# A change to a kernel

A Trainium2 kernel in raw Bass. Each change is traced through the code before it is run; then its result is given, and at the end why.

## The inputs

From the reference program:

~~~python
D_MODEL = 1024
BATCH = 1
SEQ = 1024
DEPTH = 1
D_MIX = D_MODEL
D_HGRN = D_MIX // 2
D_CONV = D_MIX - D_HGRN
HGRN_HEAD_DIM = 128
HGRN_HEADS = D_HGRN // HGRN_HEAD_DIM
CHUNK = 64
CONV_WIDTH = 31
CONV_PAD = CONV_WIDTH // 2
N_IN = 5 * D_HGRN + 2 * D_CONV
PEER_HEADS = 8
PEER_KEYS = 128
PEER_EXPERTS = PEER_KEYS * PEER_KEYS
PEER_TOPK = 16
PEER_DKEY = 256
PEER_HALF = PEER_DKEY // 2
PEER_BLOCK = 128
EPS = 1e-6
kernel_name = 'hgrn2_conformer_peer_hybrid_encoder'
_drawn_inputs = setup_inputs
def setup_inputs(seed: int = 0) -> dict:
    key = jax.random.key(seed)
    ks = jax.random.split(key, 24)
    nrm = jax.random.normal
    f32 = jnp.float32
    Dm = D_MODEL
    return {
        'x': nrm(ks[0], (BATCH, SEQ, Dm), f32),
        'c': nrm(ks[1], (BATCH, Dm), f32),
        'ada_w': nrm(ks[2], (DEPTH, Dm, 6 * Dm), f32) * (0.5 * Dm ** -0.5),
        'ada_b': nrm(ks[3], (DEPTH, 6 * Dm), f32) * 0.02,
        'norm_mix_g': 1.0 + 0.05 * nrm(ks[4], (DEPTH, Dm), f32),
        'w_in': nrm(ks[5], (DEPTH, Dm, N_IN), f32) * Dm ** -0.5,
        'lb_gamma_fwd': 0.1 * nrm(ks[6], (DEPTH + 1, D_HGRN), f32),
        'lb_gamma_bwd': 0.1 * nrm(ks[7], (DEPTH + 1, D_HGRN), f32),
        'hgrn_norm_g': 1.0 + 0.05 * nrm(ks[8], (DEPTH, D_HGRN), f32),
        'conv_w': nrm(ks[9], (DEPTH, CONV_WIDTH, D_CONV), f32) * CONV_WIDTH ** -0.5,
        'conv_b': 0.02 * nrm(ks[10], (DEPTH, D_CONV), f32),
        'conv_ln_g': 1.0 + 0.05 * nrm(ks[11], (DEPTH, D_CONV), f32),
        'conv_ln_b': 0.02 * nrm(ks[12], (DEPTH, D_CONV), f32),
        'w_out': nrm(ks[13], (DEPTH, D_MIX, Dm), f32) * D_MIX ** -0.5,
        'norm_ffn_g': 1.0 + 0.05 * nrm(ks[14], (DEPTH, Dm), f32),
        'peer_wq': nrm(ks[15], (DEPTH, Dm, PEER_HEADS * PEER_DKEY), f32) * Dm ** -0.5,
        'peer_keys1': nrm(ks[16], (DEPTH, PEER_KEYS, PEER_HALF), f32) * PEER_HALF ** -0.5,
        'peer_keys2': nrm(ks[17], (DEPTH, PEER_KEYS, PEER_HALF), f32) * PEER_HALF ** -0.5,
        'peer_u': nrm(ks[18], (DEPTH, PEER_EXPERTS, Dm), f32) * Dm ** -0.5,
        'peer_v': nrm(ks[19], (DEPTH, PEER_EXPERTS, Dm), f32),
        'final_ada_w': nrm(ks[20], (Dm, 2 * Dm), f32) * (0.5 * Dm ** -0.5),
        'final_ada_b': 0.02 * nrm(ks[21], (2 * Dm,), f32),
        'final_norm_g': 1.0 + 0.05 * nrm(ks[22], (Dm,), f32),
    }
def setup_inputs(seed=0):
    import zlib
    import numpy as np
    out = dict(_drawn_inputs(seed))
    spreads = {}
    factors = {'norm_mix_g': 2.798,
     'lb_gamma_fwd': 8.0,
     'lb_gamma_bwd': 8.0,
     'hgrn_norm_g': 3.813,
     'conv_b': 16.163,
     'conv_ln_g': 11.946,
     'conv_ln_b': 29.683,
     'norm_ffn_g': 3.073}
    for name, (base, spread) in spreads.items():
        noise = np.random.default_rng([zlib.crc32(name.encode()), seed]).standard_normal(out[name].shape)
        drawn = base * np.exp(spread * noise) if base else spread * noise
        out[name] = __import__('jax').numpy.asarray(drawn.astype(out[name].dtype))
    for name, factor in factors.items():
        out[name] = (out[name] * factor).astype(out[name].dtype)
    return out
~~~

## The kernel

This version passes the check below. Parts that the changes do not touch are left out, as marked.

~~~python
from contextlib import ExitStack
import numpy as np
import concourse.bass as bass
from concourse import mybir
F32 = mybir.dt.float32
BF16 = mybir.dt.bfloat16
F32R = mybir.dt.float32r
U32 = mybir.dt.uint32
I32 = mybir.dt.int32
ALU = mybir.AluOpType
ACT = mybir.ActivationFunctionType
AX = mybir.AxisListType
P = 128
T = 1024
D = 1024
DC = D // P
HALF = 512
HEADS = 4
CHUNK = 64
# ... lines 20 to 22 left out
CONV_C = 4
# ... lines 24 to 29 left out
NT = len(TILES)
ADA_AT = 2
EARLY_TAPS = 7
PE_TAPS = 6
# ... lines 34 to 40 left out
WT = 32
EPS = 1e-6
LOWEST = -3.0e38
COL = {}
_at = 0
for _name, _n in (("mod_b", 64), ("g_mix", 8), ("g_ffn", 8), ("g_fin", 8), ("c", 8), ("g_hgrn", 4),
                  ("conv_b", 4), ("ln_g", 4), ("ln_b", 4), ("gam_f", 8), ("gam_b", 8),
                  ("conv_w", 4 * CONV_W)):
    COL[_name] = (_at, _at + _n)
    _at += _n
NCOL = _at
KB = 1024
BASE = 16512
R0 = BASE
F0 = BASE + 128 * KB
C0 = F0 + 72 * KB
CB = 7 * KB
class Mem:
    pass
def two(ap):
    return ap.rearrange("p (h t) -> p h t", h=2)
def rev(ap, back):
    return ap[:, ::-1] if back else ap
def by_half(ap):
# ... lines 65 to 82 stand in the diff
            pool.memset(m.mask[:, :, :], 1)
            pool.drain()
            pool.affine_select(out=m.ident[:, :], in_=m.ident[:, :], compare_op=ALU.not_equal, fill=1.0,
                               base=0, pattern=[[-1, P]], channel_multiplier=1)
            for back in range(2):
# ... lines 88 to 167 stand in the diff
                pool.tensor_tensor(flat[0], raw[:, n, :], flat[1].bitcast(F32), ALU.subtract).then_inc(w_split, 1)
            pool.wait_ge(first_hi, 1)
# ... lines 170 to 196 stand in the diff
            pe.wait_ge(w_split, 2)
            for k in range(DC):
                pe.wait_ge(lo_ready, k + 1)
                for s in range(2):
                    project(pe, ps[s], m.w_hi[s], m.w_lo[s], m.hn_hi, m.hn_lo, (k,))
            pe.drain()
# ... lines 203 to 208 stand in the diff
            dve.drain()
            for d in range(2):
# ... lines 211 to 220 stand in the diff
            dve.drain()
            dve.reciprocal(lbt[:, 2:4, :], lbt[:, 0:2, :])
            dve.drain()
            for d in range(2):
# ... lines 225 to 233 stand in the diff
            dve.drain()
            dve.scalar_tensor_tensor(m.mods[:, 1, :], m.mods[:, 1, :], 1.0, col("g_mix"), ALU.add, ALU.mult)
            dve.drain()
            def remainder(k):
                dve.wait_ge(hi_ready, k + 1)
                dve.tensor_tensor(m.hn_lo[:, :, k, :], two(x[:, k, :]), m.hn_hi[:, :, k, :].bitcast(F32), ALU.subtract)\
                   .then_inc(lo_ready, 1)
# ... lines 241 to 250 stand in the diff
    def __init__(self, m, sem, name, raw):
        self.raw = raw
        self.hi, self.lo = m.w_hi, m.w_lo
        self.arrived = [sem(f"{name}_arrived{s}") for s in range(2)]
        self.rounded, self.split, self.used = sem(f"{name}_rounded"), sem(f"{name}_split"), sem(f"{name}_used")
    def begin(self, pe):
        for s in range(2):
            pe.sem_inc(self.arrived[s], 16)
        for count, start in ((self.rounded, 2), (self.split, 4), (self.used, 2)):
            pe.sem_inc(count, start)
    def load(self, sp, pair, s, src):
        sp.wait_ge(self.split, pair * 2 + s + 1)
        sp.dma_start(self.raw[s][:, :, :], src).then_inc(self.arrived[s], 16)
    def round(self, act, pair, s):
        act.wait_ge(self.arrived[s], pair * 16 + 16)
        act.wait_ge(self.used, pair * 2 + s + 1)
        act.activation(self.hi[s][:, :, :], self.raw[s][:, :, :], ACT.Copy).then_inc(self.rounded, 1)
    def remainder(self, pool, pair, s):
        pool.wait_ge(self.rounded, pair * 2 + s + 1)
        pool.tensor_tensor(self.lo[s][:, :, :], self.raw[s][:, :, :], self.hi[s][:, :, :].bitcast(F32),
                           ALU.subtract).then_inc(self.split, 1)
    def ready(self, pe, pair, s):
        pe.wait_ge(self.split, pair * 2 + s + 3)
def project(pe, out, w_hi, w_lo, x_hi, x_lo, ks=range(DC), halves=range(2), first=0, last=DC - 1):
    for k in ks:
        for h in halves:
            c = slice(h * HALF, (h + 1) * HALF)
            pe.matmul(out[:, c], w_hi[:, k, :], x_hi[:, h, k, :], start=(k == first), stop=False)
            pe.matmul(out[:, c], w_hi[:, k, :], x_lo[:, h, k, :], start=False, stop=False)
        for h in halves:
            c = slice(h * HALF, (h + 1) * HALF)
            mm = pe.matmul(out[:, c], w_lo[:, k, :], x_hi[:, h, k, :], start=False, stop=(k == last))
    return mm
def head_inputs(m):
    h, W = Mem(), 4 * KB
    h.low = [m.at(f"head_low{d}", [P, T], F32, F0 + W * d) for d in range(2)]
    h.kk = [m.at(f"head_k{d}", [P, T], F32, F0 + W * (2 + d)) for d in range(2)]
    h.q = [m.at(f"head_q{s}", [P, T], F32, F0 + W * (4, 16)[s]) for s in range(2)]
    h.vT, h.o = (m.at(f"head_{n}", [P, T], F32, F0 + W * k) for n, k in (("vT", 5), ("o", 17)))
    h.qe, h.ku, h.qr, h.kr = ([m.at(f"head_{n}{d}", [P, T], F32, F0 + W * (8 + k + 4 * d)) for d in range(2)]
                              for k, n in enumerate(("qe", "ku", "qr", "kr")))
    h.reset = m.at("head_reset", [P, T], F32, R0 + 124 * KB)
    return h
def scan_of(m, dve, d):
    low = m.head.low[d]
    b = low[:, :].rearrange("p (n c) -> p n c", c=CHUNK)
    mid, last = (CHUNK // 2 - 1, CHUNK - 1) if d == 0 else (CHUNK // 2, 0)
    spread = lambda i: b[:, :, i:i + 1].broadcast_to([P, NCH, CHUNK])
    chunks = lambda ap: ap.rearrange("p (n c) -> p n c", c=CHUNK)
    dve.tensor_tensor_scan(rev(low[:, :], d), m.head.reset[:, :], rev(low[:, :], d), 0.0, ALU.mult, ALU.add)
# ... lines 301 to 304 left out
def front(nc, m, io, sem):
    at, col = m.at, m.col
# ... lines 307 to 321 left out
    ada = at("s2_ada", [P, 6, D], F32, f[8])
# ... lines 323 to 325 left out
    sq = at("s3_sq", [P, T], F32, e + 24 * KB)
# ... lines 327 to 331 left out
    ctx = ExitStack()
    with ctx:
        w = Weights(m, sem, "s2w", m.front_raw)
        ps = m.ps
# ... lines 336 to 341 left out
        ada_in = [sem(f"s2_ada_in{s}") for s in range(6)]
        ada_used, mod_ready, mod_taken, zeroed = sem("s2_adau"), sem("s2_mod"), sem("s2_modt"), sem("s2_zeroed")
        row_ready, row_taken, reset_ready = sem("s2_row_r"), sem("s2_row_t"), sem("s2_reset")
# ... lines 345 to 359 left out
        o_ready, o_copied, sq_ready = sem("s3_o_r"), sem("s3_o_c"), sem("s3_sq_r")
        mix_hi, lo_pool, lo_dve, mixed = sem("s3_mix_hi"), sem("s3_lo_pool"), sem("s3_lo_dve"), sem("s3_mixed")
        mix_in = [sem(f"s3_mix_in{i}") for i in range(2 * HEADS - 1)]
# ... lines 363 to 365 left out
        block = ctx.enter_context(nc.Block())
# ... lines 367 to 370 left out
        def place(part, d, odd, i):
            first = odd if d == 0 else 1 - odd
# ... lines 373 to 377 left out
        raw = [at(f"s3_mix{i}", [P, T], F32, f[n]) for i, n in enumerate((0, 1, 2, 3, 4, 5, 9))]
# ... lines 379 to 391 left out
        def _(sp):
            for n in range(2, NT):
                k = n - ADA_AT
                if 0 <= k < DC:
                    if k:
                        sp.wait_ge(ada_used, k)
                    for s in range(6):
                        sp.dma_start(ada[:, s, :], io["ada"][2 + s][:, k, :]).then_inc(ada_in[s], 16)
                src = io["w_in"][n + 2] if n + 2 < NT else io["w_out"][n + 2 - NT]
                wait_split(sp, n)
                sp.dma_start(w.raw[n % 2][:, :, :], src).then_inc(w.arrived[n % 2], 16)
            sp.wait_ge(conv_stored, 16 * CONV_C)
            for b in range(2):
                sp.wait_ge(pm_ready[b], 8 * (HEADS - 1) + 4)
                sp.wait_ge(qe_ready[b], HEADS)
            for i, k in enumerate(FROM_DRAM):
                if k < HEADS:
                    sp.wait_ge(stored, 16 * (k + 1))
                sp.dma_start(raw[i][:, :], m.mix[k]).then_inc(mix_in[i], 16)
            sp.dma_start(next_w[0][:, :, :], io["w_out"][2]).then_inc(second_in, 16)
            sp.wait_ge(o_ready, HEADS)
            for i in range(2):
                sp.dma_start(next_x[:, i, :], io["xT"][i]).then_inc(next_in, 16)
            sp.dma_start(next_w[1][:, :, :], io["w_out"][3]).then_inc(next_in, 16)
            sp.wait_ge(next_in, 48)
        @block.gpsimd
        def _(pool):
            w.remainder(pool, 1, 1)
            pool.memset(hd.reset[:, :], 1.0)
            pool.drain()
            pool.memset(hd.reset[:, 0::CHUNK], 0.0)
            pool.drain().then_inc(reset_ready, 1)
            for n in range(16, 20):
                w.remainder(pool, n // 2, n % 2)
            pool.wait_ge(conv_done, CONV_C)
            for d in range(2):
                pool.memset(st[d][:, :, :], 0.0)
            pool.drain().then_inc(st_zero, 1)
            pool.wait_ge(conv_stored, 16 * CONV_C)
            for d in range(2):
                pool.memset(state[d][:, 0, :], 0.0)
            pool.drain().then_inc(state_zero, 1)
            for n in range(20, NT + 2):
                w.remainder(pool, n // 2, n % 2)
            for i, k in enumerate(FROM_DRAM):
                if i % 2 == 0:
                    pool.wait_ge(mix_hi, i + 1)
                    pool.tensor_tensor(m.hn_lo[:, :, k, :], two(raw[i][:, :]), m.hn_hi[:, :, k, :].bitcast(F32),
                                       ALU.subtract).then_inc(lo_pool, 1)
            pool.wait_ge(second_hi, 1)
            pool.tensor_tensor(m.second[1][:, :, :], next_w[0][:, :, :], m.second[0][:, :, :].bitcast(F32), ALU.subtract)
        @block.tensor
        def _(pe):
# ... lines 445 to 460 left out
            def ada_rows(k):
                for s in range(6):
                    pe.wait_ge(ada_in[s], 16 * (k + 1))
# ... lines 464 to 467 left out
                for v in range(2):
                    for h in range(2):
                        part = 32 * (2 * v + h)
# ... lines 471 to 473 left out
            def columns():
                pe.wait_ge(row_taken, 1)
# ... lines 476 to 479 left out
                pe.drain().then_inc(mod_ready, 1)
# ... lines 481 to 486 left out
            def recurrence(h, before, inside):
# ... lines 488 to 503 left out
                def scores(out, j, d, half):
                    c = (4 * half + j) * P
                    for quad in range(4):
                        rows, t0, t1 = allowed(quad, d)
# ... lines 508 to 525 left out
                for part in range(4):
                    for odd in range(2):
                        def products(out, j):
                            d = j // 2
                            n, c = place(part, d, odd, j % 2)
                            rows = slice(odd * CHUNK, (odd + 1) * CHUNK)
# ... lines 532 to 545 left out
            def sums(h):
                pe.wait_ge(sq_ready, h + 1)
                for b in range(2):
                    mm = pe.matmul(po[:, b * HALF:(b + 1) * HALF], m.ones[:, :], sq[:, b * HALF:(b + 1) * HALF],
                                   start=True, stop=True)
                mm.then_inc(sums_ready, 1)
# ... lines 552 to 566 left out
            pe.wait_ge(zeroed, 1)
            for n in range(2, 16):
                project_part(n, range(DC))
                if 0 <= n - ADA_AT < DC:
                    ada_rows(n - ADA_AT)
                    if n - ADA_AT == DC - 1:
                        pe.drain().then_inc(row_ready, 1)
# ... lines 574 to 617 left out
        def _(act):
            def round_tile(n):
                w.round(act, n // 2, n % 2)
            def sigmoid(c):
# ... lines 622 to 624 left out
                act.activation(sig[:, :], ps[0][:, :], ACT.Sigmoid).then_inc(sig_ready, 1)
                act.drain().then_inc(evac, 1)
            def linear(c):
                act.wait_ge(w.used, tile_of("glu", c) + 3)
                act.wait_ge(glu_done, c)
                act.activation(abuf[:, :], ps[1][:, :], ACT.Copy).then_inc(a_ready, 1)
# ... lines 631 to 675 left out
            def take_rows():
                act.wait_ge(row_ready, 1)
                act.activation(rows4[:, :], po[:, :], ACT.Copy)
                act.activation(rows2[:, :], pv[:, 0:HALF], ACT.Copy)
                act.drain().then_inc(row_taken, 1)
            def power(h, d):
                act.wait_ge(prep[d], h + 1)
                last = CHUNK - 1 if d == 0 else 0
                act.activation(ku[d][:, :], ku[d][:, :], ACT.Exp).then_inc(ku_power[d], 1)
# ... lines 685 to 694 left out
            def root_of(h):
# ... lines 696 to 698 left out
                act.activation(r[:, :], po[:, :], ACT.Ln, scale=1.0 / P, bias=m.eps[:, 0:1]).then_inc(sums_taken, 1)
# ... lines 700 to 702 left out
            def square_of(h):
                act.wait_ge(o_copied, h + 1)
                act.activation(sq[:, :], o[:, :], ACT.Square)
                act.drain().then_inc(sq_ready, 1)
            def logs(h):
                for d in range(2):
                    act.activation(low[d][:, :], low[d][:, :], ACT.Ln, scale=m.omlb[:, d, h:h + 1],
                                   bias=m.lb[:, d, h:h + 1])
# ... lines 711 to 730 left out
            def conv_norm():
                for c in range(CONV_C):
# ... lines 733 to 735 left out
                    act.activation(conv_sq[c % 2][:, :], acc[:, c, :], ACT.Square).then_inc(conv_sq_ready, 1)
                act.wait_ge(var_ready, 1)
                act.activation(r[:, :], pv[:, :], ACT.Ln, scale=1.0 / DCONV, bias=m.eps[:, 0:1]).then_inc(var_taken, 1)
                act.drain()
                act.activation(r[:, :], r[:, :], ACT.Exp, scale=-0.5).then_inc(conv_root, 1)
            def conv_out():
                for c in range(CONV_C):
                    act.wait_ge(xr, c + 1)
                    lg, lb = COL["ln_g"][0] + c, COL["ln_b"][0] + c
                    act.activation(acc[:, c, :], acc[:, c, :], ACT.Silu, scale=m.cols[:, lg:lg + 1],
                                   bias=m.cols[:, lb:lb + 1])
                    act.drain()
                    act.dma_start(m.mix[HEADS + c], acc[:, c, :]).then_inc(conv_stored, 16)
# ... lines 749 to 776 left out
            act.wait_ge(mod_ready, 1)
# ... lines 778 to 840 left out
            for i, k in enumerate(FROM_DRAM):
                act.wait_ge(mix_in[i], 16)
                act.activation(m.hn_hi[:, :, k, :], two(raw[i][:, :]), ACT.Copy).then_inc(mix_hi, 1)
            square_of(3)
            act.wait_ge(second_in, 16)
            act.activation(m.second[0][:, :, :], next_w[0][:, :, :], ACT.Copy).then_inc(second_hi, 1)
            root_of(3)
            act.wait_ge(done, HEADS)
            act.activation(m.hn_hi[:, :, HEADS - 1, :], two(o[:, :]), ACT.Copy).then_inc(mix_hi, 1)
            act.wait_ge(stored, 16 * (HEADS - 1))
        @block.vector
        def _(dve):
            cw = m.cols[:, COL["conv_w"][0]:COL["conv_w"][1]].rearrange("p (c k) -> p c k", c=CONV_C)
            bias = m.cols[:, COL["conv_b"][0]:COL["conv_b"][1]]
# ... lines 855 to 860 left out
            def scale(h):
# ... lines 862 to 874 left out
            def gated(c):
# ... lines 876 to 878 left out
                src = abuf if c else ps[1]
                dve.tensor_tensor(hp[:, PAD:PAD + T], src[:, :], sig[:, :], ALU.mult).then_inc(glu_done, 1)
                dve.drain()
            def remainder(n):
                dve.wait_ge(w.rounded, n + 1)
                dve.tensor_tensor(w.lo[n % 2][:, :, :], w.raw[n % 2][:, :, :], w.hi[n % 2][:, :, :].bitcast(F32),
                                  ALU.subtract).then_inc(split_dve, 1)
            def taps(c, ks):
                first = PE_TAPS if c == CONV_C - 1 else 0
# ... lines 888 to 943 left out
            for h in range(HEADS):
                for d in range(2):
                    for half in range(2):
                        dve.wait_ge(pm_ready[half], 8 * h + 3 + d)
                        for quad in range(4):
                            rows, t0, t1 = allowed(quad, d)
# ... lines 950 to 994 left out
def step4(nc, m, io, sem):
    at = m.at
    h1 = at("s4_h1", [P, 2, DC, HALF], F32, F0)
    x = m.next_x[:, :, :].rearrange("p a (h t) -> p (a h) t", h=2)
    sq = at("s4_sq", [P, 4, HALF], F32, F0 + 56 * KB)
    y = at("s4_y", [P, DC, HALF], F32, R0 + 32 * KB)
    r = m.r = at("s4_r", [P, 2, HALF], F32, F0 + 68 * KB)
    sq_sum = at("s4_sq_sum", [P, 2, HALF], F32, F0 + 36 * KB)
# ... lines 1003 to 1007 left out
    ctx = ExitStack()
    with ctx:
        ps = m.ps
        m.pu = m.hold.enter_context(nc.psum_tensor("s4_pu", [P, 2, HALF], F32))
        ps_q = [m.pu[:, s, :] for s in range(2)]
        ps_ss = ctx.enter_context(nc.psum_tensor("s4_ss", [P, 2, HALF], F32))
        x_in = [sem(f"s4_x_in{s}") for s in range(4)]
        w_in = [sem(f"s4_w_in{s}") for s in range(2)]
        rounded, split = sem("s4_rounded"), sem("s4_split")
        summed, h1_ready, sq_ready, sq_used, sq_summed = (sem(f"s4_{n}") for n in ("sum", "h1r", "sqr", "squ", "sqs"))
        ss_ready, root = [sem(f"s4_ss_r{h}") for h in range(2)], sem("s4_root")
        xn_ready, y_hi, y_lo, stored = (sem(f"s4_{n}") for n in ("xn", "yhi", "ylo", "st"))
        block = ctx.enter_context(nc.Block())
        def parts(j):
            return (out_hi[j], out_lo[j]) if j < 5 else (m.w_hi[j - 5], m.w_lo[j - 5])
        def raw(j):
            return m.next_w[(j + 1) % 2]
        @block.sync
        def _(sp):
            def load_w(j):
                if j >= 2:
                    sp.wait_ge(split, j - 1)
                src = io["w_out"][j + 3] if j < 5 else io["wq"][j - 5]
                sp.dma_start(raw(j)[:, :, :], src).then_inc(w_in[(j + 1) % 2], 16)
            load_w(1)
            for i, (k, h) in enumerate(ITEMS):
                sp.wait_ge(h1_ready, 1 if i < 2 else 2 if i < 4 else i - 1)
                sp.dma_start(x[:, i % 4, :], io["xT"][k][:, h * HALF:(h + 1) * HALF]).then_inc(x_in[i % 4], 16)
                if 3 <= i < 8:
                    load_w(i - 1)
            for k in range(2):
                sp.dma_start(two(m.h1[k]), h1[:, :, k, :]).then_inc(stored, 16)
            for i, (k, h) in enumerate(ITEMS):
                sp.wait_ge(h1_ready, i + 3)
                sp.dma_start(m.h1[k][:, h * HALF:(h + 1) * HALF], h1[:, h, k, :]).then_inc(stored, 16)
            sp.wait_ge(stored, 16 * (2 + len(ITEMS)))
        @block.scalar
        def _(act):
# ... lines 1046 to 1080 left out
        def _(pool):
            for j in range(7):
                pool.wait_ge(rounded, j + 1)
                hi, lo = parts(j)
                pool.tensor_tensor(lo[:, :, :], raw(j)[:, :, :], hi[:, :, :].bitcast(F32), ALU.subtract).then_inc(split, 1)
        @block.tensor
        def _(pe):
            def tile_half(i):
                k, h = ITEMS[i]
                if k > 2:
                    pe.wait_ge(split, k - 2)
                pe.wait_ge(h1_ready, i + 1)
                hi, lo = m.second if k == 2 else parts(k - 3)
                project(pe, ps[k % 2], hi, lo, m.hn_hi, m.hn_lo, halves=(h,)).then_inc(summed, 1)
            def square_sums(h):
                pe.wait_ge(sq_summed, h + 1)
                pe.wait_ge(sq_ready, LAST[h] + 3)
                pe.matmul(ps_ss[:, h, :], m.ones[:, :], sq_sum[:, h, :], start=True, stop=False)
                pe.matmul(ps_ss[:, h, :], m.ones[:, :], sq[:, LAST[h] % 4, :], start=False, stop=True).then_inc(ss_ready[h], 1)
            for i in range(len(ITEMS)):
                tile_half(i)
                if i == 6:
                    square_sums(0)
            pe.wait_ge(split, 7)
            for k in range(DC):
                pe.wait_ge(y_lo, k + 1)
                for s in range(2):
                    project(pe, ps_q[s], m.w_hi[s], m.w_lo[s], m.hn_hi, m.hn_lo, (k,), (0,))
                if k == 3:
                    square_sums(1)
            pe.drain()
        @block.vector
        def _(dve):
# ... lines 1114 to 1127 left out
            def remainder(k):
                dve.wait_ge(y_hi, k + 1)
                dve.scalar_tensor_tensor(m.hn_lo[:, 0, k, :], y[:, k, :], m.mods[:, 3, k:k + 1],
                                         m.hn_hi[:, 0, k, :].bitcast(F32), ALU.add, ALU.subtract).then_inc(y_lo, 1)
# ... lines 1132 to 1172 left out
PICK_STEPS = 6
# ... lines 1174 to 1221 left out
SIDE_ROWS = 40
def wanted(m):
# ... lines 1224 to 1226 left out
    first = (SIDE_ROWS, 0, 0, 0)
# ... lines 1228 to 1238 left out
V_TILES = list(range(KEYS - KEPT, KEYS)) + list(range(KEYS - KEPT))
# ... lines 1240 to 1260 left out
def step6(nc, m, io, sem):
    at = m.at
# ... lines 1263 to 1289 left out
    sq = [at(f"s6_sq{h}", [P, DC, HALF], F32, o) for h, o in ((0, R0 + 104 * KB), (1, F0 + 32 * KB))]
# ... lines 1291 to 1302 left out
    part = [at(f"s6_part{s}", [P, P], F32, F0 + 62 * KB + 512 * s) for s in range(4)]
# ... lines 1304 to 1318 left out
    ctx = ExitStack()
    with ctx:
        pu = m.pu
        pw = ctx.enter_context(nc.psum_tensor("s6_pw", [P, 2, HALF], F32))
        ph, py = m.ps
        landed = [sem(f"s6_landed{s}") for s in range(RING + SIDE)]
        taken, side_done = sem("s6_taken"), sem("s6_side_done")
        row_ready, ranked = sem("s6_row_ready"), sem("s6_ranked")
# ... lines 1327 to 1342 left out
        w_in = [sem(f"s6_w_in{s}") for s in range(2)]
# ... lines 1344 to 1346 left out
        h2_ready, sq_ready, ss_ready, root, xn_ready, done, stored = (
# ... lines 1348 to 1351 left out
        block = ctx.enter_context(nc.Block())
# ... lines 1353 to 1363 left out
        def _(sp):
# ... lines 1365 to 1385 left out
            def load_w(g):
# ... lines 1387 to 1394 left out
                sp.dma_start(wr[g % 2][:, :, :, :], w4[:, 0:HALF // WT - 1, n:n + WG, :]).then_inc(w_in[g % 2], 16)
# ... lines 1396 to 1405 left out
            def load_v(n):
# ... lines 1407 to 1410 left out
                sp.dma_start(vt[n % VR][:, :, :], io["v_tiles"][V_TILES[VG * n] // VG]).then_inc(v_in[n % VR], 16)
# ... lines 1412 to 1427 left out
            for part in h1_dense:
                n = part.shape[1]
                sp.dma_start(part[:, :, :], back[:, k:k + n, HALF:T]).then_inc(dense_in, 16)
# ... lines 1431 to 1433 left out
            for h in (1, 0):
                for k in range(DC):
                    sp.wait_ge(done[h], k + 1)
                    sp.dma_start(io["out"][k][:, h * HALF:(h + 1) * HALF], y[:, h, k, :]).then_inc(stored[h], 16)
# ... lines 1438 to 1440 left out
        def _(pool):
            def gather(s, kind, b, j):
                pool.indirect_dma_start(out=slot[s][:, :], out_offset=None, in_=io[kind],
                                        in_offset=bass.IndirectOffsetOnAxis(ap=row[b][:, j:j + 1], axis=0))\
                    .then_inc(landed[s], 16)
            def fetch(i):
                kind, b, j = wanted(i)
                if j == 0:
                    pool.wait_ge(row_ready, b + 1)
                if i >= RING:
                    pool.wait_ge(taken, i - RING + 1)
                gather(i % RING, kind, b, j)
            def fetch_side(j):
                if j >= SIDE:
                    pool.wait_ge(side_done, j - SIDE + 1)
                gather(RING + j % SIDE, "v", 0, j)
            for h in range(1, PH):
                for s in range(2):
                    wq.remainder(pool, h, s)
            pool.wait_ge(h_turned, SPARSE)
            asked = 0
            for n in range(-QT, KEYS):
                for i in range(asked, sparse_by(n + 1)):
                    fetch(i)
                    asked = i + 1
                for j in range(SIDE_ROWS):
                    if side_tile(j) == n + 1:
                        fetch_side(j)
            for i in range(asked, SPARSE_OPS):
                fetch(i)
        @block.tensor
        def _(pe):
# ... lines 1473 to 1541 left out
            for h in range(1, PH):
                for s in range(2):
                    wq.ready(pe, h, s)
                    pe.wait_ge(q_ready, h * 2 + s + 1)
                    project(pe, pu[:, s, :], wq.hi[s], wq.lo[s], m.hn_hi, m.hn_lo, halves=(0,)).then_inc(wq.used, 1)
# ... lines 1547 to 1594 left out
            def squares(h, ks):
                for k in ks:
                    pe.wait_ge(sq_ready[h], k + 1)
                    mm = pe.matmul(ss[h], m.ones[:, :], sq[h][:, k, :], start=(k == 0), stop=(k == DC - 1))
                if DC - 1 in ks:
                    mm.then_inc(ss_ready[h], 1)
# ... lines 1601 to 1613 left out
        def _(act):
# ... lines 1615 to 1629 left out
            def dense_query(i):
# ... lines 1631 to 1633 left out
                act.activation(gst[i % 2][:, :], pu[:, i % 2, :], ACT.Copy).then_inc(gelu_done, 1)
# ... lines 1635 to 1643 left out
            def softmax(i):
# ... lines 1645 to 1647 left out
                act.activation(w, w, ACT.Exp).then_inc(ex_out, 1)
# ... lines 1649 to 1665 left out
            def later_parts(a, r):
# ... lines 1667 to 1671 left out
                for x in range(2):
                    for i in range(8):
                        q, t = divmod(i, 2)
                        o = act.activation(hotw[n % 2][1 + x][:, q, :, t], hot1[n % 2][:, q, :, t], ACT.Copy,
                                           scale=rest[:, x, 8 * r + i:8 * r + i + 1])
# ... lines 1677 to 1680 left out
            def diagonal(j):
# ... lines 1682 to 1685 left out
                act.activation(diag[j % 4][:, :], m.ident[:, :], ACT.Copy, scale=dot[0][:, j:j + 1]).then_inc(diag_ready, 1)
            def take_y():
                act.wait_ge(side_done, SIDE_ROWS)
                act.activation(hB[:, 0, :], py[:, :], ACT.Copy).then_inc(y_taken, 1)
            def query(h, s):
# ... lines 1691 to 1693 left out
                act.activation(q[s][:, :], pu[:, s, :], ACT.Copy).then_inc(q_ready, 1)
# ... lines 1695 to 1698 left out
            for h in range(PH):
# ... lines 1700 to 1706 left out
                act.activation(hn[:, h, :], hn[:, h, :], ACT.Identity, bias=m.mods[:, 3, h:h + 1]).then_inc(hn_ready, 1)
            for turned, b, src in ((1, 1, py[:, :]), (3, 3, pu[:, :, :].rearrange("p a t -> p (a t)")),
                                   (4, 2, pw[:, :, :].rearrange("p a t -> p (a t)"))):
                act.wait_ge(h_turned, turned)
                act.activation(hB[:, b, :], src, ACT.Copy).then_inc(h_kept, 1)
# ... lines 1712 to 1743 left out
            def square(h, ks):
                for k in ks:
                    act.wait_ge(h2_ready[h], k + 1)
                    act.activation(sq[h][:, k, :], y[:, h, k, :], ACT.Square).then_inc(sq_ready[h], 1)
# ... lines 1748 to 1753 left out
            def root_of(h):
                act.wait_ge(ss_ready[h], 1)
                act.activation(spread[h][:, :], ss[h], ACT.Ln, scale=1.0 / D, bias=m.eps[:, 0:1])
                act.drain()
                act.activation(spread[h][:, :], spread[h][:, :], ACT.Exp, scale=-0.5).then_inc(root[h], 1)
# ... lines 1759 to 1771 left out
        def _(dve):
# ... lines 1773 to 1838 left out
            def rows(i):
                dve.scalar_tensor_tensor(row[RANKED[i]][:, :], pair[:, 0, :], float(KEYS), pair[:, 1, :],
                                         ALU.mult, ALU.add).then_inc(row_ready, 1)
            def ranking(i, x):
                if x < 3 * PH:
                    if x == 0:
                        dve.wait_ge(sc_in[i % 2], 16 * ((i - MADE_PICKS) // 2 + 1))
                    pair, step = divmod(x, PICK_STEPS)
# ... lines 1847 to 1894 left out
            def sparse(i):
# ... lines 1896 to 1918 left out
                else:
                    if j > (0 if b else SIDE_ROWS):
                        dve.wait_ge(taken, number["v", b, j - 1] + 1)
                    dve.scalar_tensor_tensor(y, s, dot[b][:, j:j + 1], y, ALU.mult, ALU.add).then_inc(taken, 1)
            def product_of(i):
                n, last = V_TILES[i], HALF - WT
# ... lines 1925 to 1934 left out
                dve.wait_ge(w_in[i // WG % 2], 16 * (i // (2 * WG) + 1))
# ... lines 1936 to 1963 left out
            for n in range(-QT, KEYS):
                steps = rank_steps(n)
# ... lines 1966 to 1989 left out
            def residual(h, k):
                part = h1_sparse[:, k, :] if h == 0 else (h1_dense[0][:, k, :] if k < 4 else h1_dense[k // 2 - 1][:, k % 2, :])
                dve.scalar_tensor_tensor(y[:, h, k, :], bank(k) if h else y[:, 0, k, :], m.mods[:, 5, k:k + 1], part,
                                         ALU.mult, ALU.add).then_inc(h2_ready[h], 1)
# ... lines 1994 to 2006 left out
    m.hold.close()
STEPS = (step1, front, step4, step6)
def encoder_layer(nc, io, out, steps=4, scratch="Internal"):
    m = Mem()
    m.at = lambda name, shape, dt, off: nc.alloc_sbuf_tensor_at(name, shape, dt, offset=off)
# ... lines 2012 to 2019 left out
    m.cols = constant("cols", [P, NCOL])
    m.ident = constant("ident", [P, P])
    m.ones = constant("ones", [P, P])
    m.iota = constant("iota", [P, KEYS])
    m.mask = constant("mask", [P, 2, P], I32)
    m.keysT = constant("keysT", [P, 2, KEYS])
    m.mods = constant("mods", [P, 8, DC])
    m.cact = constant("cact", [P, DC])
    m.turn = constant("turn", [P, P], F32R)
    m.eps = constant("eps", [P, 1])
    m.lb = constant("lb", [P, 2, HEADS])
    m.omlb = constant("omlb", [P, 2, HEADS])
    m.dec = constant("dec", [P, 2, NCH])
    m.hn_hi = m.at("hn_hi", [P, 2, DC, HALF], F32R, R0)
    m.hn_lo = m.at("hn_lo", [P, 2, DC, HALF], F32R, R0 + 32 * KB)
    m.w_hi = [m.at(f"w_hi{s}", [P, DC, P], F32R, R0 + 64 * KB + s * 8 * KB) for s in range(2)]
    m.w_lo = [m.at(f"w_lo{s}", [P, DC, P], F32R, R0 + 68 * KB + s * 8 * KB) for s in range(2)]
    m.head = head_inputs(m)
    m.picks = [Picks(m, R0 + 104 * KB + 6144 * s, s) for s in range(MADE_PICKS)]
    m.y = m.at("y", [P, 2, DC, HALF], F32, R0 + 48 * KB)
    m.col = lambda name: m.cols[:, COL[name][0]:COL[name][1]]
    dram = lambda name, shape: nc.dram_tensor(name, shape, F32, kind=scratch).ap()
    m.mix = dram("s_mix", [2 * HEADS, P, T])
    m.h1 = dram("s_h1", [DC, P, T])
# ... lines 2044 to 2055 stand in the diff
    from concourse import bacc
    from concourse.bass_utils import run_bass_kernel_spmd
    arrays = layouts(inputs)
    nc = bacc.Bacc("TRN2", target_bir_lowering=False, num_devices=1)
    io = {k: nc.dram_tensor(f"in_{k}", v.shape, mybir.dt.from_np(v.dtype), kind="ExternalInput").ap()
          for k, v in arrays.items()}
    out = nc.dram_tensor("out_T", (DC, P, T), F32, kind="ExternalOutput").ap()
    encoder_layer(nc, io, out)
    r = run_bass_kernel_spmd(nc, [{f"in_{k}": v for k, v in arrays.items()}], core_ids=[0])
    got = r.results[0]["out_T"].reshape(D, T)
    return np.ascontiguousarray(got.T).reshape(1, T, D)
def layouts(inputs):
    a = {k: np.asarray(v) for k, v in inputs.items()}
    chunks = lambda v: v.reshape(-1, P).T
    def tiles(w):
        return w.reshape(DC, P, -1, P).transpose(2, 1, 0, 3)
    w = tiles(a["w_in"][0])
    q, ff, fb, i, g, ca, cg = (4 * n for n in range(7))
    first = {"ff": ff, "fb": fb, "q": q, "v": i, "g": g, "sig": cg, "glu": ca}
    order = [first[kind] + h for kind, h in TILES]
    mods = np.concatenate([a["ada_w"][0], a["final_ada_w"]], axis=1)
    cols = np.concatenate(
# ... lines 2078 to 2082 left out
    out = {
        "xT": a["x"][0].T.reshape(DC, P, T),
        "cols": cols,
        "ada": mods.reshape(DC, P, 8, D).transpose(2, 1, 0, 3),
        "w_in": w[order],
        "w_out": tiles(a["w_out"][0]),
        "wq": tiles(a["peer_wq"][0]),
        "keysT": np.stack([a["peer_keys1"][0].T, a["peer_keys2"][0].T], axis=1),
        "u": a["peer_u"][0],
        "v": a["peer_v"][0],
        "v_tiles": a["peer_v"][0].reshape(KEYS // 4, 4, KEYS, D).transpose(0, 2, 1, 3),
# ... lines 2094 to 2096 left out
~~~

## The check

Each version is built for the chip and then run in the instruction-level simulator with its race detector on. The run must end, and the outputs must be finite and agree with the reference within bounds. A version can fail by a data race, a semaphore race, a deadlock, NaN or inf, wrong values, a read of memory that it has not written, or a refusal by the build. The simulator fills memory that was never written with NaN and refuses most reads of bytes that still belong to an earlier tile.

## Change 1, to the kernel above

~~~diff
--- before.py
+++ after.py
@@ -65,18 +65,91 @@
     return ap.rearrange("p v (h c) -> p v h c", h=2)
 def of_halves(ps):
     return ps[:, 0:HALF].rearrange("p (c v h r) -> p v h c r", c=DC // 2, v=2, h=2)[:, :, :, :, 0]
-def constants(nc, m, io, sem):
-    dma = sem("cols_in")
-    with nc.Block() as block:
+def step1(nc, m, io, sem):
+    at = m.at
+    x = at("s1_x", [P, DC, T], F32, F0)
+    ada = at("s1_ada", [P, 2, DC, D], F32, R0 + 64 * KB)
+    rows = at("s1_rows", [P, HALF], F32, F0 + 62 * KB)
+    sq = at("s1_sq", [P, 2, T], F32, F0 + 32 * KB)
+    r = at("s1_r", [P, T], F32, F0 + 48 * KB)
+    raw = at("s1_raw", [P, 2, T], F32, F0 + 40 * KB)
+    lbt = at("s1_lbt", [P, 8, HEADS], F32, F0 + 61 * KB)
+    sq_sum = at("s1_sq_sum", [P, T], F32, F0 + 52 * KB)
+    ADA_PIECES = (range(0, 4), range(4, 6), range(6, 7), range(7, 8))
+    col = m.col
+    ctx = ExitStack()
+    with ctx:
+        m.hold = ExitStack()
+        ps = m.ps = [m.hold.enter_context(nc.psum_tensor(f"s1_ps{v}", [P, T], F32)) for v in range(2)]
+        ps_row = ctx.enter_context(nc.psum_tensor("s1_row", [P, HALF], F32))
+        ps_mod = ctx.enter_context(nc.psum_tensor("s1_mod", [P, HALF], F32))
+        ps_ss = ctx.enter_context(nc.psum_tensor("s1_ss", [P, T], F32))
+        x_in = [sem(f"s1_x_in{k}") for k in range(DC)]
+        ada_in = [sem(f"s1_ada_in{k}") for k in range(2 * len(ADA_PIECES))]
+        cact_done, sq_ready, sq_used = sem("s1_cact"), sem("s1_sq_r"), sem("s1_sq_u")
+        zeroed, row_ready, row_taken = sem("s1_zeroed"), sem("s1_row_r"), sem("s1_row_t")
+        ss_ready, inv_ready, r_ready, mod_ready = sem("s1_ss"), sem("s1_inv"), sem("s1_r_s"), sem("s1_mod_r")
+        y_ready, hi_ready, lbe, lbx = sem("s1_y_r"), sem("s1_hi"), sem("s1_lbe"), sem("s1_lbx")
+        lo_ready, w_split = sem("s1_lo"), sem("s1_w_s")
+        w_in, w_rounded = [sem(f"s1_w_in{s}") for s in range(2)], sem("s1_w_r")
+        ahead, first_hi = sem("s1_ahead"), sem("s1_first_hi")
+        cols_in, made_here, sq_summed = sem("s1_cols_in"), sem("s1_made_here"), sem("s1_sq_summed")
+        m.first = [at(f"s1_first{i}", [P, DC, P], F32R, F0 + (56 + 4 * i) * KB) for i in range(2)]
+        m.front_raw = raw_weights(m, "s2w", R0 + 112 * KB)
+        block = ctx.enter_context(nc.Block())
         @block.sync
         def _(sp):
-            sp.dma_start(m.cols[:, :], io["cols"]).then_inc(dma, 16)
-            sp.dma_start(m.keysT[:, :, :], io["keysT"]).then_inc(dma, 16)
-            sp.wait_ge(dma, 32)
+            sp.dma_start(x[:, 0, :], io["xT"][0]).then_inc(x_in[0], 16)
+            sp.dma_start(m.cols[:, :], io["cols"]).then_inc(cols_in, 16)
+            for k in range(1, DC):
+                sp.dma_start(x[:, k, :], io["xT"][k]).then_inc(x_in[k], 16)
+            for n, ks in enumerate(ADA_PIECES):
+                if n == 1:
+                    for w in range(2):
+                        sp.dma_start(raw[:, w, :], io["w_in"][w].rearrange("p k m -> p (k m)")).then_inc(w_in[w], 16)
+                for v in range(2):
+                    sp.dma_start(ada[:, v, ks[0]:ks[-1] + 1, :], io["ada"][v][:, ks[0]:ks[-1] + 1, :])\
+                        .then_inc(ada_in[2 * n + v], 16)
+            sp.dma_start(m.keysT[:, :, :], io["keysT"]).then_inc(cols_in, 16)
+            sp.wait_ge(row_ready, 1)
+            for s in range(2):
+                sp.dma_start(m.front_raw[s][:, :, :], io["w_in"][2 + s]).then_inc(ahead, 16)
+            sp.wait_ge(ahead, 32)
+            sp.wait_ge(cols_in, 32)
+        @block.scalar
+        def _(act):
+            for k in range(DC):
+                if k == 1:
+                    act.wait_ge(cols_in, 16)
+                    act.activation(m.cact[:, :], col("c"), ACT.Silu).then_inc(cact_done, 1)
+                act.wait_ge(x_in[k], 16)
+                if k >= 2:
+                    act.wait_ge(sq_used, k - 1)
+                act.activation(sq[:, k % 2, :], x[:, k, :], ACT.Square).then_inc(sq_ready, 1)
+            for n in range(2):
+                act.wait_ge(w_in[n], 16)
+                act.activation(m.w_hi[n][:, :, :].rearrange("p k m -> p (k m)"), raw[:, n, :], ACT.Copy)\
+                    .then_inc(w_rounded, 1)
+                if n == 0:
+                    act.wait_ge(made_here, 1)
+                    act.wait_ge(ss_ready, 1)
+                    act.activation(r[:, :], ps_ss[:, :], ACT.Ln, scale=1.0 / D, bias=m.eps[:, 0:1])
+                    act.drain()
+                    act.activation(r[:, :], r[:, :], ACT.Exp, scale=-0.5).then_inc(r_ready, 1)
+                    act.wait_ge(lbx, 1)
+                    act.activation(lbt[:, 4:8, :], lbt[:, 0:4, :], ACT.Exp).then_inc(lbe, 1)
+            act.wait_ge(row_ready, 1)
+            act.activation(rows[:, :], ps_row[:, :], ACT.Copy).then_inc(row_taken, 1)
+            for k in range(DC):
+                act.wait_ge(y_ready, k + 1)
+                act.activation(m.hn_hi[:, :, k, :], two(x[:, k, :]), ACT.Copy).then_inc(hi_ready, 1)
+            act.wait_ge(ahead, 32)
+            act.activation(m.first[0][:, :, :], m.front_raw[0][:, :, :], ACT.Copy).then_inc(first_hi, 1)
         @block.gpsimd
         def _(pool):
             pool.memset(m.ones[:, :], 1.0)
             pool.memset(m.eps[:, :], EPS)
+            pool.drain().then_inc(made_here, 1)
             pool.memset(m.ident[:, :], 0.0)
             pool.iota(m.iota[:, :], [[1, KEYS]], base=0, channel_multiplier=0,
                       allow_small_or_imprecise_dtypes=True)
@@ -88,80 +161,11 @@
                 sg = -1 if back else 1
                 pool.affine_select(out=m.mask[:, back, :], in_=m.mask[:, back, :], compare_op=ALU.is_ge,
                                    fill=0, base=0, pattern=[[sg, P]], channel_multiplier=-sg)
-            pool.drain()
+            pool.drain().then_inc(made_here, 1)
             pool.memset(m.mask[0:CHUNK, :, CHUNK:P], 0)
             pool.memset(m.mask[CHUNK:P, :, 0:CHUNK], 0)
             pool.drain()
             pool.tensor_copy(m.turn[:, :], m.ident[:, :])
-            pool.drain()
-def step1(nc, m, io, sem):
-    at = m.at
-    x = at("s1_x", [P, DC, T], F32, F0)
-    ada = at("s1_ada", [P, 2, DC, D], F32, R0 + 64 * KB)
-    rows = at("s1_rows", [P, HALF], F32, F0 + 62 * KB)
-    sq = at("s1_sq", [P, 2, T], F32, F0 + 32 * KB)
-    r = at("s1_r", [P, T], F32, F0 + 48 * KB)
-    raw = at("s1_raw", [P, 2, T], F32, F0 + 40 * KB)
-    lbt = at("s1_lbt", [P, 8, HEADS], F32, F0 + 61 * KB)
-    col = m.col
-    ctx = ExitStack()
-    with ctx:
-        m.hold = ExitStack()
-        ps = m.ps = [m.hold.enter_context(nc.psum_tensor(f"s1_ps{v}", [P, T], F32)) for v in range(2)]
-        ps_row = ctx.enter_context(nc.psum_tensor("s1_row", [P, HALF], F32))
-        ps_mod = ctx.enter_context(nc.psum_tensor("s1_mod", [P, HALF], F32))
-        ps_ss = ctx.enter_context(nc.psum_tensor("s1_ss", [P, T], F32))
-        x_in = [sem(f"s1_x_in{k}") for k in range(DC)]
-        ada_in = [sem(f"s1_ada_in{k}") for k in range(4)]
-        cact_done, sq_ready, sq_used = sem("s1_cact"), sem("s1_sq_r"), sem("s1_sq_u")
-        zeroed, row_ready, row_taken = sem("s1_zeroed"), sem("s1_row_r"), sem("s1_row_t")
-        ss_ready, inv_ready, r_ready, mod_ready = sem("s1_ss"), sem("s1_inv"), sem("s1_r_s"), sem("s1_mod_r")
-        y_ready, hi_ready, lbe, lbx = sem("s1_y_r"), sem("s1_hi"), sem("s1_lbe"), sem("s1_lbx")
-        lo_ready, w_split = sem("s1_lo"), sem("s1_w_s")
-        w_in, w_rounded = [sem(f"s1_w_in{s}") for s in range(2)], sem("s1_w_r")
-        ahead, first_hi = sem("s1_ahead"), sem("s1_first_hi")
-        m.first = [at(f"s1_first{i}", [P, DC, P], F32R, F0 + (56 + 4 * i) * KB) for i in range(2)]
-        m.front_raw = raw_weights(m, "s2w", R0 + 112 * KB)
-        block = ctx.enter_context(nc.Block())
-        @block.sync
-        def _(sp):
-            for k in range(DC):
-                sp.dma_start(x[:, k, :], io["xT"][k]).then_inc(x_in[k], 16)
-            for n in range(4):
-                v, ks = n % 2, slice(n // 2 * 4, n // 2 * 4 + 4)
-                sp.dma_start(ada[:, v, ks, :], io["ada"][v][:, ks, :]).then_inc(ada_in[n], 16)
-            sp.wait_ge(sq_used, DC)
-            for n in range(2):
-                sp.dma_start(raw[:, n, :], io["w_in"][n].rearrange("p k m -> p (k m)")).then_inc(w_in[n], 16)
-            sp.wait_ge(row_ready, 1)
-            for s in range(2):
-                sp.dma_start(m.front_raw[s][:, :, :], io["w_in"][2 + s]).then_inc(ahead, 16)
-            sp.wait_ge(ahead, 32)
-        @block.scalar
-        def _(act):
-            act.activation(m.cact[:, :], col("c"), ACT.Silu).then_inc(cact_done, 1)
-            for k in range(DC):
-                act.wait_ge(x_in[k], 16)
-                if k >= 2:
-                    act.wait_ge(sq_used, k - 1)
-                act.activation(sq[:, k % 2, :], x[:, k, :], ACT.Square).then_inc(sq_ready, 1)
-            act.wait_ge(lbx, 1)
-            act.activation(lbt[:, 4:8, :], lbt[:, 0:4, :], ACT.Exp).then_inc(lbe, 1)
-            act.wait_ge(inv_ready, 1)
-            act.activation(r[:, :], r[:, :], ACT.Sqrt).then_inc(r_ready, 1)
-            act.wait_ge(row_ready, 1)
-            act.activation(rows[:, :], ps_row[:, :], ACT.Copy).then_inc(row_taken, 1)
-            for n in range(2):
-                act.wait_ge(w_in[n], 16)
-                act.activation(m.w_hi[n][:, :, :].rearrange("p k m -> p (k m)"), raw[:, n, :], ACT.Copy)\
-                    .then_inc(w_rounded, 1)
-            for k in range(DC):
-                act.wait_ge(y_ready, k + 1)
-                act.activation(m.hn_hi[:, :, k, :], two(x[:, k, :]), ACT.Copy).then_inc(hi_ready, 1)
-            act.wait_ge(ahead, 32)
-            act.activation(m.first[0][:, :, :], m.front_raw[0][:, :, :], ACT.Copy).then_inc(first_hi, 1)
-        @block.gpsimd
-        def _(pool):
             for n in range(2):
                 pool.wait_ge(w_rounded, n + 1)
                 flat = [x[n][:, :, :].rearrange("p k m -> p (k m)") for x in (m.w_lo, m.w_hi)]
@@ -170,27 +174,30 @@
             pool.tensor_tensor(m.first[1][:, :, :], m.front_raw[0][:, :, :], m.first[0][:, :, :].bitcast(F32), ALU.subtract)
         @block.tensor
         def _(pe):
-            for k in range(DC):
-                pe.wait_ge(sq_ready, k + 1)
+            def sums(src, first, last):
                 for h in range(2):
-                    mm = pe.matmul(ps_ss[:, h * HALF:(h + 1) * HALF], m.ones[:, :],
-                                   sq[:, k % 2, h * HALF:(h + 1) * HALF], start=(k == 0), stop=(k == DC - 1))
-                mm.then_inc(sq_used, 1)
-            mm2 = pe.drain()
-            mm2.then_inc(ss_ready, 1)
+                    mm = pe.matmul(ps_ss[:, h * HALF:(h + 1) * HALF], m.ones[:, :], src[:, h * HALF:(h + 1) * HALF],
+                                   start=first, stop=last)
+                return mm
+            pe.wait_ge(made_here, 1)
+            pe.wait_ge(sq_summed, 1)
+            sums(sq_sum, True, False)
+            pe.wait_ge(sq_ready, DC)
+            sums(sq[:, (DC - 1) % 2, :], False, True).then_inc(ss_ready, 1)
             pe.wait_ge(cact_done, 1)
             pe.wait_ge(zeroed, 1)
-            for k in range(DC):
-                if k % 4 == 0:
+            for n, ks in enumerate(ADA_PIECES):
+                for v in range(2):
+                    pe.wait_ge(ada_in[2 * n + v], 16)
+                for k in ks:
                     for v in range(2):
-                        pe.wait_ge(ada_in[k // 4 * 2 + v], 16)
-                for v in range(2):
-                    for h in range(2):
-                        part = 32 * (2 * v + h)
-                        pe.matmul(ps_row[part:part + 1, :], m.cact[:, k:k + 1], ada[:, v, k, h * HALF:(h + 1) * HALF],
-                                  start=(k == 0), stop=(k == DC - 1))
+                        for h in range(2):
+                            part = 32 * (2 * v + h)
+                            pe.matmul(ps_row[part:part + 1, :], m.cact[:, k:k + 1], ada[:, v, k, h * HALF:(h + 1) * HALF],
+                                      start=(k == 0), stop=(k == DC - 1))
             pe.drain().then_inc(row_ready, 1)
             pe.wait_ge(row_taken, 1)
+            pe.wait_ge(made_here, 2)
             for c in range(DC // 2):
                 pe.transpose(ps_mod[:, c * P:(c + 1) * P], rows[:, c * P:(c + 1) * P], m.ident[:, :])
             pe.drain().then_inc(mod_ready, 1)
@@ -203,6 +210,7 @@
         @block.vector
         def _(dve):
             dve.memset(ps_row[:, :], 0.0).then_inc(zeroed, 1)
+            dve.wait_ge(cols_in, 16)
             gam = m.cols[:, COL["gam_f"][0]:COL["gam_b"][1]].rearrange("p (d l h) -> p d l h", d=2, l=2)
             for d in range(2):
                 dve.tensor_tensor(lbt[:, 4 + d, :], gam[:, d, 0, :], gam[:, d, 1, :], ALU.max)
@@ -211,10 +219,16 @@
                 for l in range(2):
                     dve.tensor_tensor(lbt[:, 2 * d + l, :], gam[:, d, l, :], lbt[:, 4 + d, :], ALU.subtract)
             dve.drain().then_inc(lbx, 1)
-            dve.wait_ge(ss_ready, 1)
-            dve.tensor_scalar(r[:, :], ps_ss[:, :], 1.0 / D, EPS, ALU.mult, ALU.add)
-            dve.drain()
-            dve.reciprocal(r[:, :], r[:, :]).then_inc(inv_ready, 1)
+            dve.wait_ge(sq_ready, 2)
+            dve.tensor_tensor(sq_sum[:, :], sq[:, 0, :], sq[:, 1, :], ALU.add).then_inc(sq_used, 2)
+            for k in range(2, DC - 1):
+                dve.drain()
+                dve.wait_ge(sq_ready, k + 1)
+                dve.tensor_tensor(sq_sum[:, :], sq_sum[:, :], sq[:, k % 2, :], ALU.add).then_inc(sq_used, 1)
+            dve.drain().then_inc(sq_summed, 1)
+            dve.wait_ge(r_ready, 1)
+            for k in range(DC):
+                dve.tensor_tensor(x[:, k, :], x[:, k, :], r[:, :], ALU.mult)
             dve.wait_ge(lbe, 1)
             for d in range(2):
                 dve.tensor_tensor(lbt[:, d, :], lbt[:, 4 + 2 * d, :], lbt[:, 5 + 2 * d, :], ALU.add)
@@ -225,9 +239,6 @@
                 dve.tensor_tensor(m.lb[:, d, :], lbt[:, 4 + 2 * d, :], lbt[:, 2 + d, :], ALU.mult)
             dve.drain()
             dve.tensor_scalar(m.omlb[:, :, :], m.lb[:, :, :], -1.0, 1.0, ALU.mult, ALU.add)
-            dve.wait_ge(r_ready, 1)
-            for k in range(DC):
-                dve.tensor_tensor(x[:, k, :], x[:, k, :], r[:, :], ALU.mult)
             dve.wait_ge(mod_ready, 1)
             dve.tensor_tensor(by_half(m.mods[:, 0:2, :]), of_halves(ps_mod),
                               by_half(col("mod_b")[:, 0:2 * DC].rearrange("p (v k) -> p v k", v=2)), ALU.add)
@@ -241,10 +252,9 @@
             for k in range(DC):
                 dve.tensor_scalar(x[:, k, :], x[:, k, :], m.mods[:, 1, k:k + 1],
                                   m.mods[:, 0, k:k + 1], ALU.mult, ALU.add).then_inc(y_ready, 1)
-                if k >= 2:
-                    remainder(k - 2)
-            for k in range(DC - 2, DC):
-                remainder(k)
+                if k >= 1:
+                    remainder(k - 1)
+            remainder(DC - 1)
 def raw_weights(m, name, raw_at):
     return [m.at(f"{name}_raw{s}", [P, DC, P], F32, raw_at + s * 4 * KB) for s in range(2)]
 class Weights:
@@ -2044,12 +2054,12 @@
     m.g = dram("s_g", [KEYS, P, HALF])
     m.w = dram("s_w", [HALF // WT, P, KEYS * WT])
     m.scores = dram("s_scores", [NB, P, 2 * PH, KEYS])
-    for n, step in enumerate((constants,) + STEPS[:steps]):
+    for n, step in enumerate(STEPS[:steps]):
         sems = []
         def sem(name):
             sems.append(nc.alloc_semaphore(name))
             return sems[-1]
-        step(nc, m, io if n < 4 else {**io, "out": out}, sem)
+        step(nc, m, io if n < 3 else {**io, "out": out}, sem)
         nc.clear_and_free_semaphores(sems)
         nc.all_engine_barrier()
 def kernel(**inputs):
~~~

### Trace

1. The diff, in order.
- `constants` goes. Its DMAs of `cols` and `keysT` and its pool setup move into `step1`.
- New names: `sq_sum` at F0+52 KB (4 KB), `ADA_PIECES`, eight `ada_in` semaphores, `cols_in`, `made_here`, `sq_summed`.
- sync: `cols` goes after x[0]; ada comes in pieces k 0-3, 4-5, 6, 7; `raw` loads follow piece 0 with no `sq_used` wait; `keysT` is on `cols_in`.
- scalar: `cact` sits inside the square loop; rounding into `m.w_hi[n]` moves ahead of `row_ready`; the root becomes Ln and Exp.
- gpsimd: two `made_here` increments, and the last drain goes.
- tensor: `sums` over `sq_sum` and sq slot 1; ada is waited for by piece.
- vector: `cols_in` wait, running sum of squares, x times r earlier, `remainder` lagging by one.
- `encoder_layer`: one step fewer, and `n < 3`.

2. Do the F0 buffers collide? x fills 0-32 KB, sq 32-40, raw 40-48, r 48-52, sq_sum 52-56, first[0] 56-60, first[1] 60-64. `lbt` (128 bytes at 61 KB) and `rows` (62-64 KB) lie inside first[1]. Pool writes first[1] only after `first_hi`, which the scalar queue raises after `y_ready` reaches 8. By then the lbt work is done and `mod_ready` has covered the reads of `rows`. `raw` does not touch sq, so the dropped `sq_used` wait guarded no shared bytes. F0 is sound.

3. Are the squares handed over in order? Vector adds slots 0 and 1 and increments `sq_used` by 2, then by 1 for each of k=2..6, ending at 7. Scalar k=2 waits for 1, met only when the count has become 2. Scalar k=4 overwrites slot 0 after `sq_used` 3, which means the k=2 add is complete. Scalar k=7 overwrites slot 1 after 6, which means the k=5 add is complete. PE reads `sq_sum` after `sq_summed` and slot 1 after `sq_ready` 8. The first pair has start=True and the second has start=False, stop=True, over banks given once each. The sum of eight squares is complete.

4. Can the root deadlock? Scalar rounds tile 0 after `w_in[0]`, then waits for `made_here` 1 and `ss_ready`. PE's `ss_ready` needs `sq_summed`, which vector reaches with waits only on `cols_in` and `sq_ready`. Scalar's `lbx` wait comes after vector's early work. No cycle. The Ln bias reads `m.eps`, memset before the drain that raises `made_here` to 1. Ln with scale 1/D, then Exp with scale -0.5, gives the reciprocal root, with a drain between.

5. Is `ident` ready for the transposes? Its affine_select precedes the second `made_here` drain, and PE waits for 2. `m.ones` is covered by count 1. Both increments come from pool in sequence, so that semaphore has one reading. The drain dropped after `m.turn` leaves later pool work on other bytes.

6. Which bytes does the moved rounding write? `m.w_hi` starts at `R0 + 64 * KB + s * 8 * KB`: w_hi[0] is R0+64-68 KB and w_hi[1] is 72-76; `m.w_lo` is 68-72 and 76-80. `ada` is `[P, 2, DC, D]` F32, 2·8·4 KB = 64 KB, at `R0 + 64 * KB`, so it covers 64-128. Hence ada[:, 0, 0, :] is w_hi[0], ada[:, 0, 1, :] is w_lo[0], ada[:, 0, 2, :] is w_hi[1] and ada[:, 0, 3, :] is w_lo[1].

7. What orders scalar's n=0 write of w_hi[0] against the ada accesses? Before the change, scalar executed `act.wait_ge(row_ready, 1)` before the rounding, and `row_ready` follows every ada matmul. Now scalar has only `act.wait_ge(w_in[0], 16)` and its earlier `x_in`, `cols_in` and `sq_used` waits.
- Against the DMA of piece 0, v=0, which writes R0+64-80: sp issues it before `raw` on the same queue, and scalar waits for the full count of `w_in[0]`. The Trainium skill, on DMA, states that two DMAs are not ordered by queue, but also that an engine's semaphore increment lands only after its earlier writes, so this load has landed.
- Against PE's read of `ada[:, 0, 0, ...]` at k=0: PE waits for ss_ready's own work, `cact_done`, `zeroed`, `ada_in[0]` and `ada_in[1]`. None of them involves `w_rounded`. Scalar's write does not wait for PE either.
So the write and the read are concurrent, with nothing on either side closing them.

8. Does n=1, or pool, fare better? For n=1 scalar has passed `ss_ready`, which PE raises before its first ada matmul; k=2 still reads 72-76 KB unordered with w_hi[1]. Pool, after `w_rounded` 1, writes w_lo[0] over ada k=1 while PE may not have read it. It waits for no row signal. The fault repeats four times. If the rounding lands first, the modulation rows use weight data in place of ada.

9. Is `cols_in` sound? `cols` and `keysT` both add 16, and sp puts no wait between them. Scalar and vector wait for 16 while both may be in flight. The skill's DMA page warns that a later DMA's early engine increments can fill such a count. That is a second hazard, of the semaphore kind. `w_in`, `x_in` and `ada_in` have one DMA each, and `ahead` is awaited only at 32.

10. Does the tail hold? Vector's `remainder(k - 1)` waits for `hi_ready` k, which scalar raises after `y_ready` k, given already. At k=1 it needs 1; the last call needs 8. With four steps, n=3 is step6 and receives `out`. Both are consistent.

11. Forecast. The overlap of w_hi and w_lo with ada is unguarded on every schedule, since the only wait that protected it, `row_ready`, now stands after the rounding. The detector should report two unordered accesses to SBUF at R0+64 KB. The shared `cols_in` is the rival; it depends on how completion of DMAs from one queue is taken, so it ranks second.

Verdict before the run: it fails with a data race (chance of passing: 4 in 100).

### Result

The version failed with a semaphore race.

~~~text
SemaphoreRace: SP (I-144) increments semaphore 137:s1_cols_in from 16 to 32 and is not ordered after DVE (I-401)'s wait for it >= 16, which can be met by SP (I-126) (incremented it to 16) and also by this update: on hardware the wait may pass after either.
~~~

## Trying a fix

Step 9 found the reported fault: SP (I-144), the `keysT` load, takes `s1_cols_in` from 16 to 32 unordered after DVE (I-401)'s wait for 16, which I-126, the `cols` load, met first. `keysT` needs its own semaphore. Steps 6 to 8's overlap also needs piece 0's reads to precede rounding.

~~~diff
--- before.py
+++ after.py
@@ -95,4 +95,5 @@
         ahead, first_hi = sem("s1_ahead"), sem("s1_first_hi")
         cols_in, made_here, sq_summed = sem("s1_cols_in"), sem("s1_made_here"), sem("s1_sq_summed")
+        keys_in, piece_read = sem("s1_keys_in"), sem("s1_piece_read")
         m.first = [at(f"s1_first{i}", [P, DC, P], F32R, F0 + (56 + 4 * i) * KB) for i in range(2)]
         m.front_raw = raw_weights(m, "s2w", R0 + 112 * KB)
@@ -111,10 +112,11 @@
                     sp.dma_start(ada[:, v, ks[0]:ks[-1] + 1, :], io["ada"][v][:, ks[0]:ks[-1] + 1, :])\
                         .then_inc(ada_in[2 * n + v], 16)
-            sp.dma_start(m.keysT[:, :, :], io["keysT"]).then_inc(cols_in, 16)
+            sp.dma_start(m.keysT[:, :, :], io["keysT"]).then_inc(keys_in, 16)
             sp.wait_ge(row_ready, 1)
             for s in range(2):
                 sp.dma_start(m.front_raw[s][:, :, :], io["w_in"][2 + s]).then_inc(ahead, 16)
             sp.wait_ge(ahead, 32)
-            sp.wait_ge(cols_in, 32)
+            sp.wait_ge(cols_in, 16)
+            sp.wait_ge(keys_in, 16)
         @block.scalar
         def _(act):
@@ -127,4 +129,5 @@
                     act.wait_ge(sq_used, k - 1)
                 act.activation(sq[:, k % 2, :], x[:, k, :], ACT.Square).then_inc(sq_ready, 1)
+            act.wait_ge(piece_read, 1)
             for n in range(2):
                 act.wait_ge(w_in[n], 16)
@@ -196,4 +199,6 @@
                             pe.matmul(ps_row[part:part + 1, :], m.cact[:, k:k + 1], ada[:, v, k, h * HALF:(h + 1) * HALF],
                                       start=(k == 0), stop=(k == DC - 1))
+                if n == 0:
+                    pe.drain().then_inc(piece_read, 1)
             pe.drain().then_inc(row_ready, 1)
             pe.wait_ge(row_taken, 1)
~~~

`cols_in` and `keys_in` then have one DMA each. All of w_hi and w_lo lies in R0+64 to 80 KB, exactly ada v=0, k 0 to 3, so a drain after piece 0 orders its loads and reads before scalar's rounding and pool's subtraction. PE reaches that drain needing only `sq_ready`, `sq_summed`, `cact_done`, `zeroed`, `made_here` and loads, all raised without the rounding, so no cycle forms. Two semaphores are added. A fault in a left-out part is the remaining risk. Chance of passing: 88 in 100.

The patched version passed the check.

The run confirms the two guards together; it does not test `piece_read` alone, and the patched version was not run on a chip. Both semaphores cure hazards that the code shows. The patch gives up an overlap: the root and the `lbt` Exp now stand behind `piece_read`, though neither needs it. The wait could follow them if that block moved ahead of the roundings.

## Why change 1 failed

Here sp puts no wait between the `cols` and `keysT` loads, so neither holds. Before the change the only wait in `constants` was for the total of 32.

The Trainium skill, on DMA, says why it matters on a chip: a DMA's 16 is the sum of separate engine increments, so a later DMA's early ones can fill the count before `cols` has all landed. The loads queued between the two do not order them.

By the code, the overlap of `ada` with `w_hi` and `w_lo` is a second fault, which no message reported. Its rule: bytes may be reused only after the old contents have landed and been read. `row_ready` supplied that order before the change.

The trace in hindsight. The fault was seen and misranked. Step 9 described it correctly; step 11 then put it second because it "depends on how completion of DMAs from one queue is taken". It does not: the missing wait between the two `cols_in` loads leaves the count open to both, so it is as independent of schedule as the overlap. Step 11 also assumed that the memory check would speak first, which no printed line shows. Its forecast of a report at R0+64 KB, and the verdict's data race, were wrong: the run reported a semaphore race.

The deciding steps 6 to 8 hold on the overlap of PE's reads of `ada` with the writes of `w_hi` and `w_lo`.

To carry over. When a change lets engines wait for a partial count on a semaphore that several DMAs increment, check that each later DMA is ordered after those waits, or after the increments that they count. A shared semaphore awaited only at its total does not have this problem.
